# Decoder stack with four attention kinds, Fourier mixing, gated convolution and FFNs

A Trainium2 kernel in Tile, and a series of changes to it. Each change is traced through the code, then its result is given.

The kernel keeps the residual `h` in SBUF and runs sparse attention, stick-breaking attention, Fourier and neighbourhood mixing, a gated convolution, cross attention, FFNs and a final norm over it. Weights arrive by DMA into `wr` tiles and are split by ScalarE and VectorE into a high and a low float32r part; TensorE sums three products per weight block in PSUM. `weave` fixes at build time how attention steps interleave with the projection units, using planned costs, delays, labels and a window. TensorE instructions keep the code's order under `manual_schedule`, while the scheduler orders the other engines and places every semaphore. Tiles of one tag share `bufs` slots, given out at first write.

## The inputs

The reference program's inputs, by name, type and shape:

~~~text
x: float32 [1, 256, 1024]
w_in_a: float32 [1, 1024, 4680]
w_out_a: float32 [1, 1024, 1024]
w_in_b: float32 [1, 1024, 4096]
w_out_b: float32 [1, 1024, 1024]
w_in_c: float32 [0, 1024, 4096]
w_out_c: float32 [0, 1024, 1024]
lambda_q1: float32 [0, 64]
lambda_k1: float32 [0, 64]
lambda_q2: float32 [0, 64]
lambda_k2: float32 [0, 64]
subln_g: float32 [0, 128]
ln_g: float32 [2, 1024]
ln_b: float32 [2, 1024]
mem_2: float32 [1, 256, 1024]
mem_norm_g_2: float32 [1024]
mix_norm_g_2: float32 [2, 1024]
w_in_ab_2: float32 [1, 1024, 2048]
rpb_2: float32 [1, 4, 15, 31]
w_out_ab_2: float32 [1, 1024, 1024]
w_in_c_2: float32 [1, 1024, 3072]
conv_c_2: float32 [1, 3, 1024]
w_out_c_2: float32 [1, 1024, 1024]
xa_norm_g_2: float32 [2, 1024]
xa_wq_2: float32 [2, 1024, 1024]
xa_wkv_2: float32 [2, 1024, 2048]
xa_wo_2: float32 [2, 1024, 1024]
ffn_norm_g_2: float32 [2, 1024]
ffn_w_up_2: float32 [2, 1024, 4096]
ffn_conv_w_2: float32 [2, 3, 2048]
ffn_conv_b_2: float32 [2, 2048]
ffn_w_down_2: float32 [2, 2048, 1024]
final_norm_g_2: float32 [1024]
~~~

## The kernel

This version passes the check below.

~~~python
from contextlib import ExitStack
import numpy as np
import concourse.bass as bass
import concourse.tile as tile
from concourse import mybir
from concourse._compat import with_exitstack
F32 = mybir.dt.float32
F32R = mybir.dt.float32r
AF = mybir.ActivationFunctionType
OP = mybir.AluOpType
AX = mybir.AxisListType
S = 256
D = 1024
KT = D // 128
HEADS = 16
ALPHA = 4.0 ** 0.25
NEG = -1e30
OUT_OF_REACH = -3.0e38
TAKEN = -3.3e38
COLS = {}
_n = 0
for _name, _w in (("mem", 8), ("mix0", 8), ("mix1", 8), ("xa0", 8), ("xa1", 8), ("ffn0", 8), ("ffn1", 8),
                  ("conv_c", 24), ("conv_w0", 48), ("conv_w1", 48), ("conv_b0", 16), ("conv_b1", 16)):
    COLS[_name] = (_n, _w)
    _n += _w
N_COLS = _n
@with_exitstack
def kernel_body(ctx: ExitStack, tc: tile.TileContext, I, out, dbg=None):
    nc = tc.nc
    V, A, T, G = nc.vector, nc.scalar, nc.tensor, nc.gpsimd
    const = ctx.enter_context(tc.tile_pool(name="const", bufs=1))
    hpool = ctx.enter_context(tc.tile_pool(name="hpool", bufs=1))
    big = ctx.enter_context(tc.tile_pool(name="big", bufs=11))
    wrp = ctx.enter_context(tc.tile_pool(name="wrp", bufs=3))
    whp = ctx.enter_context(tc.tile_pool(name="whp", bufs=6))
    wlp = ctx.enter_context(tc.tile_pool(name="wlp", bufs=6))
    sm = ctx.enter_context(tc.tile_pool(name="sm", bufs=3))
    tiny = ctx.enter_context(tc.tile_pool(name="tiny", bufs=6))
    psum = ctx.enter_context(tc.tile_pool(name="psum", bufs=1, space=bass.MemoryType.PSUM))
    ctx.enter_context(tc.manual_schedule(engines={mybir.EngineType.PE}))
    def b8(name, shape, dt=F32):
        return big.tile(shape, dt, tag="b8", name=name)
    def ps_proj(shape):
        return psum.tile(shape, F32, tag="pj", name="pj", bufs=4)
    def ps_logit(shape):
        return psum.tile(shape, F32, tag="lg", name="lg", bufs=2)
    def ps_trans(shape):
        return psum.tile(shape, F32, tag="tp", name="tp", bufs=1)
    def ps_out(shape):
        return psum.tile(shape, F32, tag="po", name="po", bufs=1)
    def s1(name, shape, dt=F32):
        return sm.tile(shape, dt, tag="s1", name=name, bufs=3)
    def s15(name, shape, dt=F32):
        return sm.tile(shape, dt, tag="s15", name=name, bufs=6)
    def s2(name, shape, dt=F32):
        return sm.tile(shape, dt, tag="s2", name=name, bufs=6)
    def s25(name, shape, dt=F32):
        return sm.tile(shape, dt, tag="s25", name=name, bufs=2)
    h = hpool.tile([128, 2, D], F32, name="h")
    xr = I["x"].rearrange("(t p) d -> p t d", p=128)
    def load_x(t):
        for c in range(2):
            nc.sync.dma_start(h[:, t, c * 512:c * 512 + 512], xr[:, t, c * 512:c * 512 + 512])
    load_x(0)
    ident = const.tile([128, 128], F32, name="ident")
    nc.scalar.dma_start(ident, I["ident"])
    rope = const.tile([128, 2, 2, 2, 32], F32, name="rope")
    nc.scalar.dma_start(rope, I["rope"].rearrange("(t p) a b c -> p t a b c", p=128))
    cols = const.tile([128, N_COLS], F32, name="cols")
    nc.scalar.dma_start(cols, I["cols"])
    bmask = const.tile([128, 128], F32, name="bmask")
    nc.scalar.dma_start(bmask, I["bmask"])
    half = const.tile([128, 1], F32, name="half")
    V.memset(half, -0.5)
    ones = const.tile([128, 256], F32, name="ones")
    V.memset(ones, 1.0)
    def col(name, i):
        o, w = COLS[name]
        return cols[:, o + i:o + i + 1]
    def wview(name):
        return I[name].rearrange("(k p) n -> p k n", p=128)
    loaded = {}
    hold = []
    def load(key, parts=1):
        if key is None or key in loaded:
            return
        name, k0, k, c0, c1 = key
        n = c1 - c0
        raw = wrp.tile([128, k, n], F32, tag="wr", name="wr")
        for a in range(0, k, k // parts):
            nc.sync.dma_start(raw[:, a:a + k // parts], wview(name)[:, k0 + a:k0 + a + k // parts, c0:c1])
        step = k // 2
        hs, ls = [], []
        with ExitStack() as behind:
            for ins in hold:
                behind.enter_context(tc.issue_after(ins.ins))
            for a in range(0, k, step):
                hi = whp.tile([128, step, n], F32R, tag="wh", name="wh")
                lo = wlp.tile([128, step, n], F32R, tag="wl", name="wl")
                A.activation(hi, raw[:, a:a + step], AF.Copy)
                V.tensor_tensor(lo, raw[:, a:a + step], hi.bitcast(F32), OP.subtract)
                hs.append(hi)
                ls.append(lo)
        every = slice(None)
        loaded[key] = ((lambda i, cs=every: hs[i // step][:, i % step, cs]),
                       (lambda i, cs=every: ls[i // step][:, i % step, cs]))
    def weight(key):
        load(key)
        return loaded.pop(key)
    def split(hi, lo, src):
        a = A.activation(hi, src, AF.Copy)
        return a, V.tensor_tensor(lo, src, hi.bitcast(F32), OP.subtract)
    class Unit:
        def __init__(self, cost, go, key=None, label=None):
            self.cost, self.go, self.key, self.label = cost, go, key, label
    def ahead(units, i, then):
        for u in units[i + 1:]:
            if u.key is not None:
                return load(u.key)
        load(then)
    def first_key(units):
        return next((u.key for u in units if u.key is not None), None)
    def run(units, then=None):
        for i, u in enumerate(units):
            load(u.key)
            ahead(units, i, then)
            u.go()
    def weave(main, *lanes, pace=0, window=2, then=None):
        now, seen = 0.0, {}
        pos = [[0] * len(jobs) for jobs in lanes]
        ready = [[0.0] * len(jobs) for jobs in lanes]
        last0 = [-1e9] * len(lanes)
        def due(n, j):
            jobs, at = lanes[n], pos[n]
            i = at[j]
            if i == len(jobs[j]) or (j and at[j - 1] <= i and at[j - 1] < len(jobs[j - 1])):
                return None
            if i == 0 and j >= window and at[j - window] < 2 and len(jobs[j - window]) > 1:
                return None
            f, c, d, lab = jobs[j][i]
            if lab is not None and lab not in seen:
                return None
            r = ready[n][j] + d
            if lab is not None:
                r = max(r, seen[lab] + 1500)
            if i == 0:
                r = max(r, last0[n] + pace)
            return r
        def step(force=False):
            nonlocal now
            best = None
            for n, jobs in enumerate(lanes):
                for j in range(len(jobs)):
                    r = due(n, j)
                    if r is not None and (force or r <= now):
                        key = (r,) if force else (-pos[n][j], r)
                        if best is None or key < best[0]:
                            best = (key, n, j, r)
            if best is None:
                return False
            _, n, j, r = best
            f, c, d, lab = lanes[n][j][pos[n][j]]
            f()
            now = max(now, r)
            if pos[n][j] == 0:
                last0[n] = now
            now += c
            pos[n][j] += 1
            ready[n][j] = now
            return True
        for i, u in enumerate(main):
            load(u.key)
            ahead(main, i, then)
            u.go()
            now += u.cost
            if u.label is not None:
                seen[u.label] = now
            step()
        while step(True):
            pass
    def label(units, name):
        units[-1].label = name
        return units
    def proj_t(name, n0, xT, evac):
        xh, xl = xT
        st = {}
        key = (name, 0, KT, n0, n0 + 256)
        def begin():
            st["w"] = weight(key)
            st["ps"] = ps_proj([128, 2, 256])
        def part(f, ks, lo):
            fs = slice(f * 128, f * 128 + 128)
            (wh, wl), ps = st["w"], st["ps"]
            for k in ks:
                if lo:
                    T.matmul(ps[:, f], wl(k, fs), xh[:, k], start=False, stop=(k == KT - 1))
                else:
                    T.matmul(ps[:, f], wh(k, fs), xh[:, k], start=(k == 0), stop=False)
                    T.matmul(ps[:, f], wh(k, fs), xl[:, k], start=False, stop=False)
        def unit(i):
            f, j = divmod(i, 3)
            def go():
                if i == 0:
                    begin()
                part(f, range(KT) if j == 2 else range(4 * j, 4 * j + 4), j == 2)
                if i == 5:
                    evac(st["ps"])
            return go
        return [Unit(870, unit(i), key if i == 0 else None) for i in range(6)]
    def proj_x(name, pieces, xT, evac, kc=4):
        xh, xl = xT
        c0, c1 = pieces[0][0], pieces[-1][1]
        st = {}
        def unit(k0, t, pi, j):
            a, b = pieces[pi]
            cs = slice(a - c0, b - c0)
            ts = slice(t * 128, t * 128 + 128)
            begin = t == 0 and pi == 0 and j == 0
            key = (name, k0, kc, c0, c1)
            def go():
                if begin:
                    if k0 == 0:
                        st["b"] = [[ps_proj([128, d - c]) for (c, d) in pieces] for _ in range(2)]
                    st["w"] = weight(key)
                wh, wl = st["w"]
                o = st["b"][t][pi]
                hk = kc // 2
                for k in range(kc) if j == 2 else range(j * hk, j * hk + hk):
                    if j < 2:
                        T.matmul(o, xh[:, k0 + k, ts], wh(k, cs), start=(k0 + k == 0), stop=False)
                        T.matmul(o, xl[:, k0 + k, ts], wh(k, cs), start=False, stop=False)
                    else:
                        T.matmul(o, xh[:, k0 + k, ts], wl(k, cs), start=False, stop=(k0 + k == KT - 1))
                if k0 + kc == KT and pi == len(pieces) - 1 and j == 2:
                    evac(t, st["b"][t])
            return Unit(kc * (b - a) * 0.422, go, key if begin else None)
        return [unit(k0, t, pi, j) for k0 in range(0, KT, kc) for t in range(2) for pi in range(len(pieces)) for j in range(3)]
    def proj_out(wname, xT, groups):
        xh, xl = xT
        st = {"b": {}, "w": {}}
        res = []
        for gi, k0 in enumerate(groups):
            first, end = gi == 0, gi == len(groups) - 1
            order = [(t, c) for t in range(2) for c in range(2)] if end else [(t, c) for c in range(2) for t in range(2)]
            def unit(t, c, j, k0=k0, first=first, end=end):
                ts = slice(t * 128, t * 128 + 128)
                key = (wname, k0, 4, c * 512, c * 512 + 512) if t == 0 and j == 0 else None
                def go():
                    if key:
                        st["w"][c] = weight(key)
                    if first and j == 0:
                        st["b"][t, c] = ps_proj([128, 512])
                    wh, wl = st["w"][c]
                    o = st["b"][t, c]
                    for k in range(4) if j == 2 else range(2 * j, 2 * j + 2):
                        if j == 2:
                            T.matmul(o, xh(k0 + k, ts), wl(k), start=False, stop=(end and k == 3))
                        else:
                            T.matmul(o, xh(k0 + k, ts), wh(k), start=(first and k == 0), stop=False)
                            T.matmul(o, xl(k0 + k, ts), wh(k), start=False, stop=False)
                return Unit(860, go, key)
            res.append([unit(t, c, j) for t, c in order for j in range(3)])
        return res, st["b"]
    def power(var):
        r = tiny.tile([128, 1], F32, name="rstd")
        G.tensor_tensor(r, var, half, OP.pow)
        return r
    def sumsq(src, ssq, c):
        junk = s2("junk", [128, 512])
        return A.activation(junk, src[:, c * 512:c * 512 + 512], AF.Square, scale=1.0 / 32.0, accum_out=ssq[:, c:c + 1])
    def rms_r(ssq):
        v = tiny.tile([128, 1], F32, name="ms")
        V.tensor_scalar(v, ssq[:, 0:1], ssq[:, 1:2], 1e-6, op0=OP.add, op1=OP.add)
        return power(v)
    def trans_half(xT, s, t, q, gname):
        xh, xl = xT
        ts = slice(t * 128, t * 128 + 128)
        ps = ps_logit([128, 4, 128])
        for i in range(4):
            k = 4 * q + i
            T.transpose(ps[:, i], s[:, k * 128:k * 128 + 128], ident)
        if gname is None:
            ks = slice(4 * q, 4 * q + 4)
            ends = split(xh[:, ks, ts], xl[:, ks, ts], ps)
        else:
            for i in range(4):
                k = 4 * q + i
                a = A.activation(xh[:, k, ts], ps[:, i], AF.Copy, scale=col(gname, k))
                v = V.scalar_tensor_tensor(xl[:, k, ts], ps[:, i], col(gname, k), xh[:, k, ts].bitcast(F32),
                                           op0=OP.mult, op1=OP.subtract)
            ends = (a, v)
        return ends
    def new_xT():
        return b8("xh", [128, KT, 256], F32R), b8("xl", [128, KT, 256], F32R)
    def add_rms(bank, t, gname=None):
        ssq = tiny.tile([128, 2], F32, name="ssq")
        for c in range(2):
            cs = slice(c * 512, c * 512 + 512)
            V.tensor_tensor(h[:, t, cs], bank[t, c], h[:, t, cs], OP.add)
            q = sumsq(h[:, t], ssq, c)
        return rms_r(ssq), q
    def scaled(dst, src, r):
        for c in range(2):
            cs = slice(c * 512, c * 512 + 512)
            i = V.tensor_scalar(dst[:, cs], src[:, cs], r, None, op0=OP.mult)
        return i
    def add_ln(bank, t, layer, gb):
        st = tiny.tile([128, 2, 6], F32, name="bnst")
        for c in range(2):
            cs = slice(c * 512, c * 512 + 512)
            V.scalar_tensor_tensor(h[:, t, cs], h[:, t, cs], ALPHA, bank[t, c], op0=OP.mult, op1=OP.add)
            V.bn_stats(st[:, c], h[:, t, cs])
        mv = tiny.tile([128, 2], F32, name="mv")
        V.bn_aggr(mv, st)
        ve = tiny.tile([128, 1], F32, name="ms")
        V.tensor_scalar(ve, mv[:, 1:2], 1e-5, None, op0=OP.add)
        r = power(ve)
        for c in range(2):
            cs = slice(c * 512, c * 512 + 512)
            V.scalar_tensor_tensor(h[:, t, cs], h[:, t, cs], mv[:, 0:1], gb[:, 0, cs], op0=OP.subtract, op1=OP.mult)
            i = V.scalar_tensor_tensor(h[:, t, cs], h[:, t, cs], r, gb[:, 1, cs], op0=OP.mult, op1=OP.add)
        return i
    def ln_params(layer):
        gb = b8("lngb", [128, 2, D])
        for i, nm in enumerate(("ln_g", "ln_b")):
            src = I[nm]
            nc.scalar.dma_start(gb[:, i], bass.AP(tensor=src.tensor, offset=src.offset + layer * D, ap=[[0, 128], [1, D]]))
        return gb
    def boundary(last, bank, gname, fill, then, ln=None):
        xT = new_xT()
        gb = ln_params(ln) if ln is not None else None
        xn = b8("xn", [128, 2, D]) if gname is not None else None
        src = {}
        nxt, then = then, first_key(fill) or then
        def norm(t):
            if ln is not None:
                i = add_ln(bank, t, ln, gb)
                if gname is None:
                    src[t] = h[:, t]
                    return [i]
                ssq = tiny.tile([128, 2], F32, name="ssq")
                for c in range(2):
                    q = sumsq(h[:, t], ssq, c)
                r = rms_r(ssq)
            else:
                r, q = add_rms(bank, t)
            src[t] = xn[:, t]
            return [scaled(xn[:, t], h[:, t], r), q]
        def transposes(t):
            for q in range(2):
                ends = trans_half(xT, src[t], t, q, gname)
            return ends
        run(last[:6], then)
        hold[:] = norm(0)
        if ln is None:
            run(last[6:10])
            transposes(0)
            run(last[10:])
            hold[:] = norm(1)
            cut = min(5, len(fill))
            run(fill[:cut], first_key(fill[cut:]) or nxt)
        else:
            run(last[6:])
            hold[:] = norm(1)
            first, cut = len(fill) // 3, (5 * len(fill)) // 6
            run(fill[:first], first_key(fill[first:]) or nxt)
            transposes(0)
            run(fill[first:cut], first_key(fill[cut:]) or nxt)
        ends = transposes(1)
        run(fill[cut:], nxt)
        hold[:] = ends
        return xT
    def dump(n):
        if dbg is not None and dbg == n:
            nc.sync.dma_start(out.rearrange("(t p) d -> p t d", p=128), h)
            return True
        return False
    KV = {}
    def memory():
        mem = b8("mem", [128, 2, D])
        nc.sync.dma_start(mem, I["mem"].rearrange("(t p) d -> p t d", p=128))
        xT = KV["m"] = (b8("mh", [128, KT, 256], F32R), b8("ml", [128, KT, 256], F32R))
        steps = []
        for t in range(2):
            ssq = tiny.tile([128, 2], F32, name="ssq")
            for c in range(2):
                sumsq(mem[:, t], ssq, c)
            s = mem[:, t]
            scaled(s, s, rms_r(ssq))
            for q in range(2):
                steps.append((lambda s=s, t=t, q=q: trans_half(xT, s, t, q, "mem"), 450, 14000 if not steps else 4000, None))
        return steps
    def kv_units(layer):
        w = f"xa_wkv{layer}"
        def lazily(us, part, nm, shape):
            f = us[0].go
            def first():
                KV[layer, part] = b8(nm, shape)
                f()
            us[0].go = first
            return us
        us = []
        for i in range(4):
            def evac(ps, i=i):
                A.activation(KV[layer, "k"][:, 2 * i:2 * i + 2], ps, AF.Copy)
            us.append(proj_t(w, i * 256, KV["m"], evac))
        lazily(us[0], "k", "kmT", [128, KT, 256])
        vs = []
        for i in range(4):
            def evac(t, bk, i=i):
                A.activation(KV[layer, "v"][:, t, i * 256:i * 256 + 256], bk[0], AF.Copy)
            vs.append(proj_x(w, [(D + i * 256, D + i * 256 + 256)], KV["m"], evac, kc=KT))
        lazily(vs[0], "v", "vm", [128, 2, D])
        return us + vs
    filler = []
    def fill(n):
        return sum((filler.pop(0) for _ in range(min(n, len(filler)))), [])
    def rotate(dst, ps, t, nh):
        v = ps.rearrange("p (h a d) -> p h a d", a=2, d=32)
        tmp = s2("ropet", [128, nh, 2, 32])
        c = rope[:, t, 0][:, None].to_broadcast([128, nh, 2, 32])
        s = rope[:, t, 1][:, None].to_broadcast([128, nh, 2, 32])
        d = dst.rearrange("p (h a d) -> p h a d", a=2, d=32)
        V.tensor_tensor(d, v, c, OP.mult)
        V.tensor_tensor(tmp, v[:, :, ::-1], s, OP.mult)
        V.tensor_tensor(d, d, tmp, OP.add)
    def heads_T(dstT, f0, src, t, nf):
        ps = ps_trans([128, nf, 128])
        for i in range(nf):
            T.transpose(ps[:, i], src[:, i * 128:i * 128 + 128], ident)
        A.activation(dstT[:, f0:f0 + nf, t * 128:t * 128 + 128], ps, AF.Copy)
    SEGS = ((0, 0, 128), (1, 128, 256))
    def head_steps(weights_of, qT, kT, v, sg, gate, oh, ol):
        st = {}
        def logits(hd):
            pb, f = (hd % 2) * 64, hd // 2
            ps = ps_logit([128, 384])
            T.matmul(ps[:, 0:128], qT[pb:pb + 64, f, 0:128], kT[pb:pb + 64, f, 0:128], start=True, stop=True)
            T.matmul(ps[:, 128:384], qT[pb:pb + 64, f, 128:256], kT[pb:pb + 64, f, 0:256], start=True, stop=True)
            st["P", hd] = weights_of(ps)
        def trans(hd):
            P = st.pop(("P", hd))
            pt_ps = ps_trans([128, 384])
            for i in range(3):
                T.transpose(pt_ps[:, i * 128:i * 128 + 128], P[:, i * 128:i * 128 + 128], ident)
            pt = st["pt", hd] = s15("pt", [128, 384])
            A.activation(pt, pt_ps, AF.Copy)
        def values(hd):
            pt = st.pop(("pt", hd))
            if hd % 2 == 0:
                st["po"] = ps_out([128, 256])
            po = st["po"]
            pb, f = (hd % 2) * 64, hd // 2
            hs = slice(hd * 64, hd * 64 + 64)
            T.matmul(po[pb:pb + 64, 0:256], v[:, 0, hs], pt[:, 0:256], start=True, stop=False)
            T.matmul(po[pb:pb + 64, 128:256], v[:, 1, hs], pt[:, 256:384], start=False, stop=True)
            if hd % 2 == 1:
                og = s1("og", [128, 256])
                if gate == 1.0:
                    V.tensor_tensor(og, po, sg[:, f], OP.mult)
                else:
                    V.scalar_tensor_tensor(og, po, gate, sg[:, f], op0=OP.mult, op1=OP.mult)
                split(oh[:, f], ol[:, f], og)
        return logits, trans, values
    def chains(steps, heads, after, after_v, costs, wait):
        logits, trans, values = steps
        return [[(lambda i=i: logits(i), costs[0], 0, after(i)), (lambda i=i: trans(i), costs[1], wait, None),
                 (lambda i=i: values(i), costs[2], 2500, after_v(i))] for i in range(heads)]
    def layer_a(xT):
        w = "w_in_a"
        qiT = b8("qiT", [128, 4, 256])
        kiT = s1("kiT", [128, 256])
        wi = const.tile([128, 2, 8], F32, name="wi")
        irots = {}
        def idx_evac(t, bk):
            raw = s25("iraw", [128, 584])
            A.activation(raw[:, :292], bk[0], AF.Copy)
            A.activation(raw[:, 292:], bk[1], AF.Copy)
            V.tensor_scalar(wi[:, t], raw[:, 512:520], 8.0 ** -0.5, None, op0=OP.mult)
            rot = irots[t] = s25("irot", [128, 640])
            rotate(rot[:, :512], raw[:, :512], t, 8)
            rotate(rot[:, 512:576], raw[:, 520:584], t, 1)
            V.tensor_copy(rot[:, 576:640], rot[:, 512:576])
        def idx_T(t):
            heads_T(qiT, 0, irots[t][:, :512], t, 4)
            heads_T(kiT[:, None], 0, irots[t][:, 512:640], t, 1)
        mask = const.tile([128, 384], F32, name="amask")
        acc = mask
        def score(hd):
            pb, f = (hd % 2) * 64, hd // 2
            ps = ps_logit([128, 384])
            for t, o, n in SEGS:
                T.matmul(ps[:, o:o + n], qiT[pb:pb + 64, f, t * 128:t * 128 + 128], kiT[pb:pb + 64, 0:n], start=True, stop=True)
            rel = s15("lgs", [128, 384])
            A.activation(rel, ps, AF.Relu, scale=0.125)
            for t, o, n in SEGS:
                if hd == 0:
                    V.tensor_scalar(acc[:, o:o + n], rel[:, o:o + n], wi[:, t, 0:1], None, op0=OP.mult)
                else:
                    V.scalar_tensor_tensor(acc[:, o:o + n], rel[:, o:o + n], wi[:, t, hd:hd + 1], acc[:, o:o + n],
                                           op0=OP.mult, op1=OP.add)
            if hd == 7:
                V.memset(acc[0:64, 64:128], OUT_OF_REACH)
                V.memset(acc[0:64, 128 + 192:128 + 256], OUT_OF_REACH)
                for r in range(8):
                    for t, o, n in SEGS:
                        m8 = tiny.tile([128, 8], F32, name="m8")
                        V.max(m8, acc[:, o:o + n])
                        V.match_replace(acc[:, o:o + n], m8, acc[:, o:o + n], TAKEN)
                V.tensor_scalar(mask, acc, TAKEN, NEG, op0=OP.is_gt, op1=OP.mult)
        qT = b8("qT", [128, KT, 256])
        kT = b8("kT", [128, KT, 256])
        v = b8("v", [128, 2, D])
        sg = b8("sg", [128, KT, 256])
        oh = b8("oh", [128, KT, 256], F32R)
        ol = b8("ol", [128, KT, 256], F32R)
        rots = {}
        def qk_half(nm, base, c):
            def evac(t, bk):
                rot = rots[nm, c, t] = s2("rot", [128, 512])
                rotate(rot, bk[0], t, 8)
            return proj_x(w, [(base + c * 512, base + c * 512 + 512)], xT, evac)
        def qk_T(nm, c, units):
            dst = qT if nm == "q" else kT
            tr = [Unit(440, lambda t=t: heads_T(dst, 4 * c, rots.pop((nm, c, t)), t, 4)) for t in range(2)]
            return units[:6] + [tr[0]] + units[6:8] + label([tr[1]], (nm, c)) + units[8:]
        def v_half(c):
            def evac(t, bk):
                A.activation(v[:, t, c * 512:c * 512 + 512], bk[0], AF.Copy)
            return proj_x(w, [(2048 + c * 512, 2048 + c * 512 + 512)], xT, evac)
        def g_piece(i):
            def evac(ps):
                e = s2("sige", [128, 2, 256])
                A.activation(e, ps, AF.Tanh, scale=0.5)
                V.scalar_tensor_tensor(sg[:, 2 * i:2 * i + 2], e, 1.0, ps, op0=OP.add, op1=OP.mult)
            return label(proj_t(w, 3072 + i * 256, xT, evac), ("g", i))
        def weights_of(ps):
            lg = s15("lgs", [128, 384])
            mx = tiny.tile([128, 2], F32, name="mx")
            for t, o, n in SEGS:
                V.tensor_tensor_reduce(out=lg[:, o:o + n], in0=ps[:, o:o + n], in1=mask[:, o:o + n], scale=1.0,
                                       scalar=-3e38, op0=OP.add, op1=OP.max, accum_out=mx[:, t:t + 1])
            nm = tiny.tile([128, 2], F32, name="nm")
            V.tensor_scalar(nm, mx, -0.125, None, op0=OP.mult)
            P = s15("P", [128, 384])
            sums = tiny.tile([128, 2], F32, name="sums")
            for t, o, n in SEGS:
                A.activation(P[:, o:o + n], lg[:, o:o + n], AF.Exp, bias=nm[:, t:t + 1], scale=0.125,
                             accum_out=sums[:, t:t + 1])
            rec = tiny.tile([128, 2], F32, name="rec")
            V.reciprocal(rec, sums)
            for t, o, n in SEGS:
                V.tensor_scalar(P[:, o:o + n], P[:, o:o + n], rec[:, t:t + 1], None, op0=OP.mult)
            return P
        early = g_piece(0) + g_piece(1) + v_half(0) + qk_half("k", 1024, 0) + qk_T("k", 0, qk_half("q", 0, 0))
        idx = proj_x(w, [(4096, 4388), (4388, 4680)], xT, idx_evac, kc=2)
        for t in range(2):
            for q in range(2):
                trans_half(xT, h[:, t], t, q, None)
            run(idx[6 * t:6 * t + 6], first_key(idx[12:]))
        run(idx[12:], first_key(early))
        jobs = [[(lambda t=t: idx_T(t), 550, 5500 + 1000 * t, None)] for t in range(2)] + [[(lambda i=i: score(i), 650, 1500 if i == 0 else 0, None)] for i in range(8)]
        weave(early, jobs, then=(w, 0, 4, 1536, 2048))
        groups, bank = proj_out("w_out_a", (lambda k, ts: oh[:, k, ts], lambda k, ts: ol[:, k, ts]), (0, 4))
        jobs = chains(head_steps(weights_of, qT, kT, v, sg, 0.5, oh, ol), HEADS,
                      lambda i: ("q", i // 8), lambda i: ("g", i // 4) if i >= 8 else None, (650, 330, 350), 6500)
        main = (qk_T("q", 0, qk_half("k", 1024, 1)) + qk_T("k", 1, qk_half("q", 0, 1)) + qk_T("q", 1, v_half(1))
                + g_piece(2) + g_piece(3))
        mem = memory()
        filler.extend(kv_units(0))
        main += fill(2) + groups[0]
        weave(main, jobs, [mem], pace=3700, window=3, then=first_key(groups[1]))
        return groups[1], bank
    def layer_b(xT):
        w = "w_in_b"
        qT = b8("qT", [128, KT, 256])
        kT = b8("kT", [128, KT, 256])
        v = b8("v", [128, 2, D])
        sg = b8("sg", [128, KT, 256])
        oh = b8("oh", [128, KT, 256], F32R)
        ol = b8("ol", [128, KT, 256], F32R)
        def qk_piece(nm, i):
            dst, base = (qT, 0) if nm == "q" else (kT, 1024)
            def evac(ps):
                A.activation(dst[:, 2 * i:2 * i + 2], ps, AF.Copy)
            return label(proj_t(w, base + i * 256, xT, evac), (nm, i))
        def v_half(c):
            def evac(t, bk):
                A.activation(v[:, t, c * 512:c * 512 + 512], bk[0], AF.Copy)
            return proj_x(w, [(2048 + c * 512, 2048 + c * 512 + 512)], xT, evac)
        def g_piece(i):
            def evac(ps):
                e = s2("sige", [128, 2, 256])
                A.activation(e, ps, AF.Sigmoid)
                V.tensor_tensor(sg[:, 2 * i:2 * i + 2], ps, e, OP.mult)
            return label(proj_t(w, 3072 + i * 256, xT, evac), ("g", i))
        def weights_of(ps):
            for o in (0, 256):
                V.tensor_tensor(ps[:, o:o + 128], ps[:, o:o + 128], bmask, OP.add)
            beta = s15("P", [128, 384])
            u = s15("lgs", [128, 384])
            A.activation(u, ps, AF.Sigmoid, scale=-0.125)
            A.activation(beta, ps, AF.Sigmoid, scale=0.125)
            for t, o, n in SEGS:
                r = u[:, o:o + n][:, ::-1]
                V.tensor_tensor_scan(r, r, ones[:, :n], 1.0, OP.mult, OP.mult)
            for t, o, n in SEGS:
                V.tensor_tensor(beta[:, o:o + n - 1], beta[:, o:o + n - 1], u[:, o + 1:o + n], OP.mult)
            return beta
        groups, bank = proj_out("w_out_b", (lambda k, ts: oh[:, k, ts], lambda k, ts: ol[:, k, ts]), (0, 4))
        jobs = chains(head_steps(weights_of, qT, kT, v, sg, 1.0, oh, ol), HEADS,
                      lambda i: ("q", i // 4), lambda i: ("g", i // 4), (650, 330, 350), 6500)
        main = qk_piece("k", 0) + qk_piece("q", 0) + v_half(0)
        main += qk_piece("k", 1) + qk_piece("q", 1) + g_piece(0) + g_piece(1)
        main += qk_piece("k", 2) + qk_piece("q", 2) + qk_piece("k", 3) + qk_piece("q", 3)
        main += v_half(1) + g_piece(2) + g_piece(3) + groups[0]
        weave(main, jobs, pace=3700, window=3, then=first_key(groups[1]))
        return groups[1], bank
    def softmax(ps, scale, bias=None):
        mx = tiny.tile([128, 2], F32, name="mx")
        if bias is not None:
            lg = s2("lg2", [128, 2, 256])
            V.scalar_tensor_tensor(lg, ps, scale, bias, op0=OP.mult, op1=OP.add)
            scale = 1.0
        else:
            lg = ps
        V.tensor_reduce(mx, lg, AX.X, OP.max)
        nm = tiny.tile([128, 2], F32, name="nm")
        V.tensor_scalar(nm, mx, -scale, None, op0=OP.mult)
        P = s2("P2", [128, 2, 256])
        sums = tiny.tile([128, 2], F32, name="sums")
        for t in range(2):
            A.activation(P[:, t], lg[:, t], AF.Exp, bias=nm[:, t:t + 1], scale=scale, accum_out=sums[:, t:t + 1])
        rec = tiny.tile([128, 2], F32, name="rec")
        V.reciprocal(rec, sums)
        for t in range(2):
            V.tensor_scalar(P[:, t], P[:, t], rec[:, t:t + 1], None, op0=OP.mult)
        return P
    def trans_P(P):
        pt_ps = ps_trans([128, 2, 256])
        for t in range(2):
            for k in range(2):
                T.transpose(pt_ps[:, k, t * 128:t * 128 + 128], P[:, t, k * 128:k * 128 + 128], ident)
        pt = s2("pt2", [128, 2, 256])
        A.activation(pt, pt_ps, AF.Copy)
        return pt
    def mix0(xT):
        w = "w_in_ab"
        dft_s = b8("dft_s", [128, 2, 2, 129])
        nc.scalar.dma_start(dft_s, I["dft_s"].rearrange("a (t p) s -> p a t s", p=128))
        dft_d = s1("dft_d", [128, 2, 128])
        nc.scalar.dma_start(dft_d, I["dft_d"].rearrange("a p d -> p a d"))
        oh = b8("oh", [128, KT, 256], F32R)
        ol = b8("ol", [128, KT, 256], F32R)
        qk = b8("naqk", [128, 8, 256])
        zv = b8("zv", [128, 8, 256])
        zf = zv[:, 0:4]
        v = zv[:, 4:8].rearrange("p (t a) b -> p t (a b)", t=2)
        st = {}
        biases = {}
        def load_bias(hd):
            biases[hd] = s2("nab", [128, 2, 256])
            nc.sync.dma_start(biases[hd], I["na_bias"][hd].rearrange("(t p) k -> p t k", p=128))
        load_bias(0)
        load_bias(1)
        def qk_piece(i):
            def evac(ps):
                A.activation(qk[:, 2 * i:2 * i + 2], ps, AF.Copy)
            return label(proj_t(w, 512 + i * 256, xT, evac), ("qk", i))
        def z_piece(i):
            def evac(ps):
                A.activation(zf[:, 2 * i:2 * i + 2], ps, AF.Copy)
            return label(proj_t(w, i * 256, xT, evac), ("z", i))
        def v_all():
            def evac(t, bk):
                A.activation(v[:, t], bk[0], AF.Copy)
            return label(proj_x(w, [(1536, 2048)], xT, evac), "v")
        def logits(hd):
            ps = ps_logit([128, 2, 256])
            for t in range(2):
                T.matmul(ps[:, t], qk[:, hd, t * 128:t * 128 + 128], qk[:, 4 + hd], start=True, stop=True)
            st["P", hd] = softmax(ps, 128.0 ** -0.5, biases.pop(hd))
            if hd < 2:
                load_bias(hd + 2)
        def trans(hd):
            st["pt", hd] = trans_P(st.pop(("P", hd)))
        def values(hd):
            pt = st.pop(("pt", hd))
            po = ps_out([128, 256])
            for k in range(2):
                T.matmul(po, v[:, k, hd * 128:hd * 128 + 128], pt[:, k], start=(k == 0), stop=(k == 1))
            og = s1("og", [128, 256])
            V.tensor_copy(og, po)
            split(oh[:, 4 + hd], ol[:, 4 + hd], og)
        def four1(g):
            z = st["z", g] = s2("zcs", [128, 2, 256])
            ps = ps_logit([128, 2, 256])
            for t in range(2):
                T.matmul(ps[:, t], zf[:, g, t * 128:t * 128 + 128], dft_d.rearrange("p a d -> p (a d)"), start=True, stop=True)
            A.activation(z, ps, AF.Copy)
        def four2(g):
            z = st.pop(("z", g))
            po = ps_out([128, 2, 256])
            for a in range(2):
                for t in range(2):
                    T.matmul(po[:, a, 0:129], z[:, t, a * 128:a * 128 + 128], dft_s[:, a, t], start=(t == 0), stop=(t == 1))
            og = s1("og", [128, 256])
            scale = float((256.0 * 128.0) ** -0.5)
            odd = s1("odd", [128, 127])
            V.tensor_scalar(odd, po[:, 1, 1:128], scale, None, op0=OP.mult)
            V.scalar_tensor_tensor(og[:, 1:128], po[:, 0, 1:128], scale, odd, op0=OP.mult, op1=OP.add)
            V.scalar_tensor_tensor(og[:, 129:256][:, ::-1], po[:, 0, 1:128], scale, odd, op0=OP.mult, op1=OP.subtract)
            V.tensor_scalar(og[:, 0:129:128], po[:, 0, 0:129:128], scale, None, op0=OP.mult)
            split(oh[:, g], ol[:, g], og)
        groups, bank = proj_out("w_out_ab", (lambda k, ts: oh[:, k, ts], lambda k, ts: ol[:, k, ts]), (4, 0))
        jobs = chains((logits, trans, values), 4, lambda i: ("qk", 2 + i // 2), lambda i: "v", (860, 440, 860), 5500)
        fourier = [[(lambda g=g: four1(g), 860, 0, ("z", 1)), (lambda g=g: four2(g), 870, 1500, None)] for g in range(4)]
        main = qk_piece(0) + qk_piece(2) + v_all() + qk_piece(1) + qk_piece(3) + z_piece(0) + z_piece(1) + groups[0]
        weave(main, jobs, fourier, then=first_key(groups[1]))
        return groups[1], bank
    def conv3(dst, src, w0, w1, w2, b=None):
        if b is None:
            V.tensor_scalar(dst, src, w1, None, op0=OP.mult)
        else:
            V.tensor_scalar(dst, src, w1, b, op0=OP.mult, op1=OP.add)
        V.scalar_tensor_tensor(dst[:, 1:256], src[:, 0:255], w0, dst[:, 1:256], op0=OP.mult, op1=OP.add)
        V.scalar_tensor_tensor(dst[:, 0:255], src[:, 1:256], w2, dst[:, 0:255], op0=OP.mult, op1=OP.add)
    def mix1(xT):
        w = "w_in_c"
        oh = b8("oh", [128, KT, 256], F32R)
        ol = b8("ol", [128, KT, 256], F32R)
        cs, ys = {}, {}
        units = []
        def piece(i):
            def gate_c(ps):
                cs[i] = s2("gc", [128, 2, 256])
                A.activation(cs[i], ps, AF.Copy)
            def conv(ps):
                c = cs.pop(i)
                y = ys[i] = s2("cy", [128, 2, 256])
                V.tensor_tensor(c, ps, c, OP.mult)
                for j in range(2):
                    f = 2 * i + j
                    conv3(y[:, j], c[:, j], col("conv_c", f), col("conv_c", 8 + f), col("conv_c", 16 + f))
            def gate_b(ps):
                y = ys.pop(i)
                V.tensor_tensor(y, ps, y, OP.mult)
                split(oh[:, 2 * i:2 * i + 2], ol[:, 2 * i:2 * i + 2], y)
            return proj_t(w, 1024 + i * 256, xT, gate_c) + proj_t(w, 2048 + i * 256, xT, conv) + proj_t(w, i * 256, xT, gate_b)
        for i in range(4):
            units += piece(i)
        groups, bank = proj_out("w_out_c", (lambda k, ts: oh[:, k, ts], lambda k, ts: ol[:, k, ts]), (0, 4))
        run(units + groups[0], first_key(groups[1]))
        return groups[1], bank
    def cross(layer, xT):
        w = f"xa_wq{layer}"
        kT, v = KV[layer, "k"], KV[layer, "v"]
        qT = b8("qT", [128, KT, 256])
        oh = b8("oh", [128, KT, 256], F32R)
        ol = b8("ol", [128, KT, 256], F32R)
        st = {}
        def q_piece(hd):
            def evac(ps):
                A.activation(qT[:, 2 * hd:2 * hd + 2], ps, AF.Copy)
            return label(proj_t(w, hd * 256, xT, evac), hd)
        def logits(hd):
            ps = ps_logit([128, 2, 256])
            for t in range(2):
                for k in range(2):
                    T.matmul(ps[:, t], qT[:, 2 * hd + k, t * 128:t * 128 + 128], kT[:, 2 * hd + k], start=(k == 0), stop=(k == 1))
            st["P", hd] = softmax(ps, 1.0 / 16.0)
        def trans(hd):
            st["pt", hd] = trans_P(st.pop(("P", hd)))
        def values(hd):
            pt = st.pop(("pt", hd))
            po = ps_out([128, 2, 256])
            for j in range(2):
                for k in range(2):
                    T.matmul(po[:, j], v[:, k, hd * 256 + j * 128:hd * 256 + j * 128 + 128], pt[:, k], start=(k == 0), stop=(k == 1))
            og = s2("og2", [128, 2, 256])
            V.tensor_copy(og, po)
            split(oh[:, 2 * hd:2 * hd + 2], ol[:, 2 * hd:2 * hd + 2], og)
        groups, bank = proj_out(f"xa_wo{layer}", (lambda k, ts: oh[:, k, ts], lambda k, ts: ol[:, k, ts]), (0, 4))
        jobs = chains((logits, trans, values), 4, lambda i: i, lambda i: None, (1720, 440, 1720), 5000)
        weave(q_piece(0) + q_piece(1) + q_piece(2) + q_piece(3) + groups[0], jobs, then=first_key(groups[1]))
        return groups[1], bank
    def ffn(layer, xT):
        w = f"ffn_w_up{layer}"
        hid = [[b8("hh", [128, KT, 256], F32R), b8("hl", [128, KT, 256], F32R)] for _ in range(2)]
        ys = {}
        units = []
        def piece(i):
            def conv(ps):
                y = ys[i] = s2("cy", [128, 2, 256])
                for j in range(2):
                    f = 2 * i + j
                    conv3(y[:, j], ps[:, j], col(f"conv_w{layer}", f), col(f"conv_w{layer}", 16 + f),
                          col(f"conv_w{layer}", 32 + f), col(f"conv_b{layer}", f))
                A.activation(y, y, AF.Gelu)
            def gate(ps):
                y = ys.pop(i)
                V.tensor_tensor(y, ps, y, OP.mult)
                hh, hl = hid[i // 4]
                s = slice(2 * i % 8, 2 * i % 8 + 2)
                split(hh[:, s], hl[:, s], y)
            return proj_t(w, 2048 + i * 256, xT, conv) + proj_t(w, i * 256, xT, gate)
        for i in range(8):
            units += piece(i)
        groups, bank = proj_out(f"ffn_w_down{layer}",
                                (lambda k, ts: hid[k // 8][0][:, k % 8, ts], lambda k, ts: hid[k // 8][1][:, k % 8, ts]),
                                (0, 4, 8, 12))
        for g in groups[:-1]:
            units += g
        run(units, first_key(groups[-1]))
        return groups[-1], bank
    def final(last, bank):
        fg = b8("fg", [128, D])
        src = I["final_g"]
        nc.scalar.dma_start(fg, bass.AP(tensor=src.tensor, offset=src.offset, ap=[[0, 128], [1, D]]))
        o = out.rearrange("(t p) d -> p t d", p=128)
        ys = b8("ys", [128, 2, D])
        for t in range(2):
            run(last[6 * t:6 * t + 6])
            r, _ = add_rms(bank, t)
            for c in range(2):
                cs = slice(c * 512, c * 512 + 512)
                V.tensor_tensor(ys[:, t, cs], h[:, t, cs], fg[:, cs], OP.mult)
            V.tensor_scalar(ys[:, t, :512], ys[:, t, :512], r, None, op0=OP.mult)
            nc.sync.dma_start(o[:, t, :512], ys[:, t, :512])
            A.activation(ys[:, t, 512:], ys[:, t, 512:], AF.Copy, scale=r)
            nc.scalar.dma_start(o[:, t, 512:], ys[:, t, 512:])
    xT = new_xT()
    load(("w_in_a", 0, 2, 4096, 4680), 2)
    load_x(1)
    last, bank = layer_a(xT)
    xT = boundary(last, bank, None, fill(2), ("w_in_b", 0, KT, 1024, 1280), ln=0)
    if dump(1):
        return
    last, bank = layer_b(xT)
    xT = boundary(last, bank, "mix0", fill(3), ("w_in_ab", 0, KT, 512, 768), ln=1)
    if dump(2):
        return
    last, bank = mix0(xT)
    filler.extend(kv_units(1))
    xT = boundary(last, bank, "xa0", fill(2), ("xa_wq0", 0, KT, 0, 256))
    if dump(3):
        return
    last, bank = cross(0, xT)
    xT = boundary(last, bank, "ffn0", fill(2), ("ffn_w_up0", 0, KT, 2048, 2304))
    if dump(4):
        return
    last, bank = ffn(0, xT)
    xT = boundary(last, bank, "mix1", fill(2), ("w_in_c", 0, KT, 1024, 1280))
    if dump(5):
        return
    last, bank = mix1(xT)
    xT = boundary(last, bank, "xa1", fill(8), ("xa_wq1", 0, KT, 0, 256))
    if dump(6):
        return
    last, bank = cross(1, xT)
    xT = boundary(last, bank, "ffn1", [], ("ffn_w_up1", 0, KT, 2048, 2304))
    if dump(7):
        return
    last, bank = ffn(1, xT)
    final(last, bank)
def _constants():
    f = np.float32
    inv = (f(1.0) / (f(10000.0) ** (np.arange(0, 64, 2, dtype=f) / f(64)))).astype(f)
    ang = np.arange(S, dtype=f)[:, None] * inv[None, :]
    c, s = np.cos(ang), np.sin(ang)
    rope = np.stack([np.stack([c, c], 1), np.stack([-s, s], 1)], 1).astype(f)
    ns, nd = np.arange(S), np.arange(128)
    ps = 2.0 * np.pi * ((ns[:, None] * ns[None, :]) % S) / S
    pd = 2.0 * np.pi * ((nd[:, None] * nd[None, :]) % 128) / 128
    dft_s = np.stack([np.cos(ps), np.sin(ps)])[:, :, :129].astype(f)
    dft_d = np.stack([np.cos(pd), -np.sin(pd)]).astype(f)
    q = np.arange(128)
    bmask = np.where(q[None, :] < q[:, None], f(0), f(NEG)).astype(f)
    i, cq = np.arange(S)[:, None] // 64, np.arange(S)[:, None] % 64
    r, ck = np.arange(S)[None, :] // 64, np.arange(S)[None, :] % 64
    start = np.clip(cq - 8, 0, 48)
    inside = (ck >= start) & (ck < start + 16)
    place = np.where(inside, (r - i + 7) * 32 + (ck - cq + 15), 31)
    return {"ident": np.eye(128, dtype=f), "rope": rope, "dft_s": dft_s, "dft_d": dft_d, "bmask": bmask}, place
def _arrays(inputs):
    a = {k: np.asarray(v) for k, v in inputs.items()}
    consts, place = _constants()
    per = lambda v: v.reshape(-1, 128).T
    parts = [a["mem_norm_g_2"], a["mix_norm_g_2"][0], a["mix_norm_g_2"][1], a["xa_norm_g_2"][0], a["xa_norm_g_2"][1],
             a["ffn_norm_g_2"][0], a["ffn_norm_g_2"][1], a["conv_c_2"][0], a["ffn_conv_w_2"][0], a["ffn_conv_w_2"][1],
             a["ffn_conv_b_2"][0], a["ffn_conv_b_2"][1]]
    d = {
        "x": a["x"][0], "mem": a["mem_2"][0],
        "w_in_a": a["w_in_a"][0], "w_out_a": a["w_out_a"][0], "w_in_b": a["w_in_b"][0], "w_out_b": a["w_out_b"][0],
        "ln_g": a["ln_g"], "ln_b": a["ln_b"],
        "w_in_ab": a["w_in_ab_2"][0], "w_out_ab": a["w_out_ab_2"][0], "w_in_c": a["w_in_c_2"][0], "w_out_c": a["w_out_c_2"][0],
        "final_g": a["final_norm_g_2"],
        "cols": np.concatenate([per(p) for p in parts], axis=1),
        "na_bias": np.pad(a["rpb_2"][0], ((0, 0), (0, 0), (0, 1)), constant_values=NEG).reshape(4, -1)[:, place],
    }
    for i in range(2):
        for n in ("xa_wq", "xa_wkv", "xa_wo", "ffn_w_up", "ffn_w_down"):
            d[f"{n}{i}"] = a[f"{n}_2"][i]
    d.update(consts)
    return {k: np.ascontiguousarray(v) for k, v in d.items()}
def kernel(**inputs):
    import concourse.bacc as _bacc
    from concourse.bass_utils import run_bass_kernel_spmd as _run
    nc = _bacc.Bacc("TRN2", target_bir_lowering=False, num_devices=1)
    arrays = {f"in_{k}_dram": v for k, v in _arrays(inputs).items()}
    ins = {k[3:-5]: nc.dram_tensor(k, v.shape, mybir.dt.from_np(v.dtype), kind="ExternalInput").ap()
           for k, v in arrays.items()}
    out = nc.dram_tensor("out_0_dram", (S, D), F32, kind="ExternalOutput").ap()
    with tile.TileContext(nc) as tc:
        kernel_body(tc, ins, out)
    r = _run(nc, [arrays], core_ids=[0])
    return r.results[0]["out_0_dram"].reshape(1, S, D)
~~~

## The check

Each version is built for the chip and then run in the instruction-level simulator with its race detector on. The run must end, and the outputs must be finite and agree with the reference within bounds. A version can fail by a data race (a PSUM bank conflict among them), a semaphore race, a deadlock, NaN or inf, wrong values, a read of memory that it has not written, or a refusal by the build. The simulator fills memory that was never written with NaN and refuses most reads of bytes that still belong to an earlier tile. Tile gives a tile its slot at its first write; tiles of one tag take their slots in the order in which the code first writes them, while other ready work may be reordered; a deadlock over slots is found when the kernel is built.

## Change 1, to the kernel above

~~~diff
--- before.py
+++ after.py
@@ -646,7 +646,7 @@
         return pt
     def mix0(xT):
         w = "w_in_ab"
-        dft_s = b8("dft_s", [128, 2, 2, 129])
+        dft_s = b8("dft_s", [128, 2, 2, 256])
         nc.scalar.dma_start(dft_s, I["dft_s"].rearrange("a (t p) s -> p a t s", p=128))
         dft_d = s1("dft_d", [128, 2, 128])
         nc.scalar.dma_start(dft_d, I["dft_d"].rearrange("a p d -> p a d"))
@@ -824,11 +824,8 @@
             r, _ = add_rms(bank, t)
             for c in range(2):
                 cs = slice(c * 512, c * 512 + 512)
-                V.tensor_tensor(ys[:, t, cs], h[:, t, cs], fg[:, cs], OP.mult)
-            V.tensor_scalar(ys[:, t, :512], ys[:, t, :512], r, None, op0=OP.mult)
-            nc.sync.dma_start(o[:, t, :512], ys[:, t, :512])
-            A.activation(ys[:, t, 512:], ys[:, t, 512:], AF.Copy, scale=r)
-            nc.scalar.dma_start(o[:, t, 512:], ys[:, t, 512:])
+                V.scalar_tensor_tensor(ys[:, t, cs], h[:, t, cs], r, fg[:, cs], op0=OP.mult, op1=OP.mult)
+                nc.sync.dma_start(o[:, t, cs], ys[:, t, cs])
     xT = new_xT()
     load(("w_in_a", 0, 2, 4096, 4680), 2)
     load_x(1)
@@ -872,7 +869,7 @@
     ns, nd = np.arange(S), np.arange(128)
     ps = 2.0 * np.pi * ((ns[:, None] * ns[None, :]) % S) / S
     pd = 2.0 * np.pi * ((nd[:, None] * nd[None, :]) % 128) / 128
-    dft_s = np.stack([np.cos(ps), np.sin(ps)])[:, :, :129].astype(f)
+    dft_s = np.stack([np.cos(ps), np.sin(ps)]).astype(f)
     dft_d = np.stack([np.cos(pd), -np.sin(pd)]).astype(f)
     q = np.arange(128)
     bmask = np.where(q[None, :] < q[:, None], f(0), f(NEG)).astype(f)
~~~

The change stores all 256 columns of the `dft_s` constant and widens its tile to match, and it makes `final` apply `r` and `fg` in one instruction per half and store both halves from the sync queue. Two things are to be checked: whether each store in `final` reads a finished half of `ys`, and whether `dft_s[:, a, t]` has as many columns as `po[:, a, 0:129]` in `four2`.

In `final`, `V.scalar_tensor_tensor(ys[:, t, cs], h[:, t, cs], r, fg[:, cs], op0=OP.mult, op1=OP.mult)` is the only writer of its 512 columns of `ys`. The next line, `nc.sync.dma_start(o[:, t, cs], ys[:, t, cs])`, reads exactly those columns. The scheduler records that read after write and makes the store wait for the instruction. The four pairs of `t` and `c` touch disjoint bytes, so each store takes a finished half.

The constant now has shape (2, 256, 256). The tile is `[128, 2, 2, 256]`, so its DMA has matching shapes, and `dft_s[:, a, t]` is a view of 256 columns.

In `four2` that view is the moving operand of a matmul whose destination is still `po[:, a, 0:129]`. The Trainium skill's page "TensorE: Matmul & The Clock Gate" gives a matmul as `lhsT.T @ rhs`, so the output has as many columns as `rhs`. Here `rhs` has 256 and the destination has 129. The first matmul of `four2(0)`, issued by a `step` of `weave`, is malformed, and the build refuses it.

Verdict: the build refuses it.

Result: the version was refused by the build.

~~~text
AssertionError: matmul output free dimension mismatch: expected 256 (rhs free dimension), but got 129
  line 178, in weave: step()
  line 163, in step: f()
  line 717, in <lambda>: fourier = [[(lambda g=g: four1(g), 860, 0, ("z", 1)), (lambda g=g: four2(g), 870, 1500, None)] for g in range(4)]
  line 706, in four2: T.matmul(po[:, a, 0:129], z[:, t, a * 128:a * 128 + 128], dft_s[:, a, t], start=(t == 0), stop=(t == 1))
~~~

## Change 2, to the kernel above

~~~diff
--- before.py
+++ after.py
@@ -388,7 +388,7 @@
             s = mem[:, t]
             scaled(s, s, rms_r(ssq))
             for q in range(2):
-                steps.append((lambda s=s, t=t, q=q: trans_half(xT, s, t, q, "mem"), 450, 14000 if not steps else 4000, None))
+                steps.append((lambda s=s, t=t, q=q: trans_half(xT, s, t, q, "mem"), 450, 30000 if not steps else 5000, None))
         return steps
     def kv_units(layer):
         w = f"xa_wkv{layer}"
@@ -481,9 +481,11 @@
             rotate(rot[:, :512], raw[:, :512], t, 8)
             rotate(rot[:, 512:576], raw[:, 520:584], t, 1)
             V.tensor_copy(rot[:, 576:640], rot[:, 512:576])
-        def idx_T(t):
-            heads_T(qiT, 0, irots[t][:, :512], t, 4)
-            heads_T(kiT[:, None], 0, irots[t][:, 512:640], t, 1)
+        def idx_T(t, part):
+            if part == 0:
+                heads_T(qiT, 0, irots[t][:, :512], t, 4)
+            else:
+                heads_T(kiT[:, None], 0, irots[t][:, 512:640], t, 1)
         mask = const.tile([128, 384], F32, name="amask")
         acc = mask
         def score(hd):
@@ -559,7 +561,7 @@
                 trans_half(xT, h[:, t], t, q, None)
             run(idx[6 * t:6 * t + 6], first_key(idx[12:]))
         run(idx[12:], first_key(early))
-        jobs = [[(lambda t=t: idx_T(t), 550, 5500 + 1000 * t, None)] for t in range(2)] + [[(lambda i=i: score(i), 650, 1500 if i == 0 else 0, None)] for i in range(8)]
+        jobs = [[(lambda t=t: idx_T(t, 0), 440, 4500 + 1500 * t, None), (lambda t=t: idx_T(t, 1), 110, 1000, None)] for t in range(2)] + [[(lambda i=i: score(i), 650, 1500 if i == 0 else 0, None)] for i in range(8)]
         weave(early, jobs, then=(w, 0, 4, 1536, 2048))
         groups, bank = proj_out("w_out_a", (lambda k, ts: oh[:, k, ts], lambda k, ts: ol[:, k, ts]), (0, 4))
         jobs = chains(head_steps(weights_of, qT, kT, v, sg, 0.5, oh, ol), HEADS,
~~~

The change splits `idx_T` into two `weave` steps, one for `qiT` and one for `kiT`, with new delays, and starts the `memory` transposes later. Two things are to be checked: whether both halves of `kiT` are written before `score(0)` reads them, and whether the PE order lets `irots[0]` give up its `s25` slot before a transpose needs `irots[1]`.

`score(0)` is chain 2 of its `weave`, and the window holds it until chain 0 has issued both steps. Units of `g_piece` cost 870, with one `step` after each. `idx_T(0, 0)`, due at 4500, follows unit six at 5220 and leaves `now` at 5660. At 6530, after unit seven, `idx_T(0, 1)` is due only at 6660, but `idx_T(1, 0)` was due at 6000 and goes. `idx_T(0, 1)` follows unit eight. After unit nine `idx_T(1, 1)` beats `score(0)` by `-pos[n][j]`. Both halves of `kiT` are written first.

The PE keeps this order, so it transposes `irots[1][:, :512]` before `irots[0][:, 512:640]`. Tag `s25` has two slots. One holds `irots[0]` until `idx_T(0, 1)`. The other, freed by the first `iraw`, holds the second `iraw`.

The first write of `irots[1]`, in `rotate`, reads that second `iraw`, which cannot be released before it. So `irots[1]` waits for `irots[0]`, which waits for `idx_T(0, 1)`, which stands on the PE behind `idx_T(1, 0)`, which waits for `irots[1]`. The circle closes: a deadlock.

Verdict: it deadlocks.

Result: the version deadlocked.

~~~text
DeadlockException: Deadlock detected!
Tile irot_310 (needed by I-312, InstTensorTensor from kernel.py::424) is waiting for a slot of tag 's25' of pool 'sm' (bufs=2); all of that tag's slots are held by iraw_306, irot_284.
Tile wh_607 (needed by I-609, InstActivation from kernel.py::100) is waiting for a slot of tag 'wh' (without tag= or offset=, a tile's tag is its name) of pool 'whp' (bufs=6); all of that tag's slots are held by wh_322, wh_326, wh_390, wh_394, wh_485, wh_489.
Tile wr_721 (needed by I-722, InstDMACopy from kernel.py::91) is waiting for a slot of tag 'wr' (without tag= or offset=, a tile's tag is its name) of pool 'wrp' (bufs=3); all of that tag's slots are held by wr_605, wr_641, wr_677.
If the tiles on a line above must be live at the same time, raise bufs= for their tag or give some of them another tag.
[cut]
~~~

## Change 3, to the kernel above

~~~diff
--- before.py
+++ after.py
@@ -700,17 +700,14 @@
             A.activation(z, ps, AF.Copy)
         def four2(g):
             z = st.pop(("z", g))
-            po = ps_out([128, 2, 256])
-            for a in range(2):
-                for t in range(2):
-                    T.matmul(po[:, a, 0:129], z[:, t, a * 128:a * 128 + 128], dft_s[:, a, t], start=(t == 0), stop=(t == 1))
+            po = ps_out([128, 256])
+            n = 0
+            for t in range(2):
+                for a in range(2):
+                    T.matmul(po, z[:, t, a * 128:a * 128 + 128], dft_s[:, a, t], start=(n == 0), stop=(n == 3))
+                    n += 1
             og = s1("og", [128, 256])
-            scale = float((256.0 * 128.0) ** -0.5)
-            odd = s1("odd", [128, 127])
-            V.tensor_scalar(odd, po[:, 1, 1:128], scale, None, op0=OP.mult)
-            V.scalar_tensor_tensor(og[:, 1:128], po[:, 0, 1:128], scale, odd, op0=OP.mult, op1=OP.add)
-            V.scalar_tensor_tensor(og[:, 129:256][:, ::-1], po[:, 0, 1:128], scale, odd, op0=OP.mult, op1=OP.subtract)
-            V.tensor_scalar(og[:, 0:129:128], po[:, 0, 0:129:128], scale, None, op0=OP.mult)
+            V.tensor_scalar(og, po, float((256.0 * 128.0) ** -0.5), None, op0=OP.mult)
             split(oh[:, g], ol[:, g], og)
         groups, bank = proj_out("w_out_ab", (lambda k, ts: oh[:, k, ts], lambda k, ts: ol[:, k, ts]), (4, 0))
         jobs = chains((logits, trans, values), 4, lambda i: ("qk", 2 + i // 2), lambda i: "v", (860, 440, 860), 5500)
~~~

The change makes `four2` accumulate its four matmuls into one 256-column `po` and scale that straight into `og`, in place of two 129-column sums combined by symmetry. Two things are to be checked: whether `dft_s[:, a, t]` supplies a column for every column of `po`, and whether one sum over `a` and `t` has the signs that `dft_d` and the former combination give.

The constant still ends in `[:, :, :129]` and the tile is still `[128, 2, 2, 129]`, so the load in `mix0` matches. `dft_s[:, a, t]` is therefore 129 columns wide. The new line is `T.matmul(po, z[:, t, a * 128:a * 128 + 128], dft_s[:, a, t], start=(n == 0), stop=(n == 3))`, with `po = ps_out([128, 256])`. A matmul makes one output column per column of its moving operand, so 129 columns are offered to a destination of 256. Columns 129 to 255 have no source. The first matmul of `four2(0)`, called from `weave`, is refused by the build.

The signs are right. `dft_d` holds the cosine and minus the sine, so `z` for `a = 1` already carries the minus of cos·cos − sin·sin, and a plain sum over `a` and `t` is the real part. The former code agrees: it added `odd` for columns 1 to 127. It subtracted `odd` for the mirrored columns, where the sine over positions changes sign. Only the width decides, and the kernel does not build.

Verdict: the build refuses it.

Result: the version was refused by the build.

~~~text
AssertionError: matmul output free dimension mismatch: expected 129 (rhs free dimension), but got 256
  line 178, in weave: step()
  line 163, in step: f()
  line 714, in <lambda>: fourier = [[(lambda g=g: four1(g), 860, 0, ("z", 1)), (lambda g=g: four2(g), 870, 1500, None)] for g in range(4)]
  line 707, in four2: T.matmul(po, z[:, t, a * 128:a * 128 + 128], dft_s[:, a, t], start=(n == 0), stop=(n == 3))
~~~

## Change 4, to the kernel above

~~~diff
--- before.py
+++ after.py
@@ -646,7 +646,7 @@
         return pt
     def mix0(xT):
         w = "w_in_ab"
-        dft_s = b8("dft_s", [128, 2, 2, 129])
+        dft_s = b8("dft_s", [128, 2, 2, 256])
         nc.scalar.dma_start(dft_s, I["dft_s"].rearrange("a (t p) s -> p a t s", p=128))
         dft_d = s1("dft_d", [128, 2, 128])
         nc.scalar.dma_start(dft_d, I["dft_d"].rearrange("a p d -> p a d"))
@@ -700,21 +700,18 @@
             A.activation(z, ps, AF.Copy)
         def four2(g):
             z = st.pop(("z", g))
-            po = ps_out([128, 2, 256])
-            for a in range(2):
-                for t in range(2):
-                    T.matmul(po[:, a, 0:129], z[:, t, a * 128:a * 128 + 128], dft_s[:, a, t], start=(t == 0), stop=(t == 1))
+            po = ps_out([128, 256])
+            n = 0
+            for t in range(2):
+                for a in range(2):
+                    T.matmul(po, z[:, t, a * 128:a * 128 + 128], dft_s[:, a, t], start=(n == 0), stop=(n == 3))
+                    n += 1
             og = s1("og", [128, 256])
-            scale = float((256.0 * 128.0) ** -0.5)
-            odd = s1("odd", [128, 127])
-            V.tensor_scalar(odd, po[:, 1, 1:128], scale, None, op0=OP.mult)
-            V.scalar_tensor_tensor(og[:, 1:128], po[:, 0, 1:128], scale, odd, op0=OP.mult, op1=OP.add)
-            V.scalar_tensor_tensor(og[:, 129:256][:, ::-1], po[:, 0, 1:128], scale, odd, op0=OP.mult, op1=OP.subtract)
-            V.tensor_scalar(og[:, 0:129:128], po[:, 0, 0:129:128], scale, None, op0=OP.mult)
+            V.tensor_scalar(og, po, float((256.0 * 128.0) ** -0.5), None, op0=OP.mult)
             split(oh[:, g], ol[:, g], og)
         groups, bank = proj_out("w_out_ab", (lambda k, ts: oh[:, k, ts], lambda k, ts: ol[:, k, ts]), (4, 0))
         jobs = chains((logits, trans, values), 4, lambda i: ("qk", 2 + i // 2), lambda i: "v", (860, 440, 860), 5500)
-        fourier = [[(lambda g=g: four1(g), 860, 0, ("z", 1)), (lambda g=g: four2(g), 870, 1500, None)] for g in range(4)]
+        fourier = [[(lambda g=g: four1(g), 860, 0, ("z", 1)), (lambda g=g: four2(g), 1720, 1500, None)] for g in range(4)]
         main = qk_piece(0) + qk_piece(2) + v_all() + qk_piece(1) + qk_piece(3) + z_piece(0) + z_piece(1) + groups[0]
         weave(main, jobs, fourier, then=first_key(groups[1]))
         return groups[1], bank
@@ -824,11 +821,8 @@
             r, _ = add_rms(bank, t)
             for c in range(2):
                 cs = slice(c * 512, c * 512 + 512)
-                V.tensor_tensor(ys[:, t, cs], h[:, t, cs], fg[:, cs], OP.mult)
-            V.tensor_scalar(ys[:, t, :512], ys[:, t, :512], r, None, op0=OP.mult)
-            nc.sync.dma_start(o[:, t, :512], ys[:, t, :512])
-            A.activation(ys[:, t, 512:], ys[:, t, 512:], AF.Copy, scale=r)
-            nc.scalar.dma_start(o[:, t, 512:], ys[:, t, 512:])
+                V.scalar_tensor_tensor(ys[:, t, cs], h[:, t, cs], r, fg[:, cs], op0=OP.mult, op1=OP.mult)
+                nc.sync.dma_start(o[:, t, cs], ys[:, t, cs])
     xT = new_xT()
     load(("w_in_a", 0, 2, 4096, 4680), 2)
     load_x(1)
@@ -872,7 +866,7 @@
     ns, nd = np.arange(S), np.arange(128)
     ps = 2.0 * np.pi * ((ns[:, None] * ns[None, :]) % S) / S
     pd = 2.0 * np.pi * ((nd[:, None] * nd[None, :]) % 128) / 128
-    dft_s = np.stack([np.cos(ps), np.sin(ps)])[:, :, :129].astype(f)
+    dft_s = np.stack([np.cos(ps), np.sin(ps)]).astype(f)
     dft_d = np.stack([np.cos(pd), -np.sin(pd)]).astype(f)
     q = np.arange(128)
     bmask = np.where(q[None, :] < q[:, None], f(0), f(NEG)).astype(f)
~~~

The change widens `dft_s` to 256 columns, sums `four2` in one `po` group at a planned cost of 1720, and fuses the scaling in `final`, storing from the sync queue. Two things are to be checked: whether the `dft_s` constant, its tile and `po` agree in width and sign, and whether the PE order from `weave` lets the `s1` and `s2` tiles of `mix0` get their slots.

The constant is (2, 256, 256), its rearranged source is `[128, 2, 2, 256]`, and the tile has that shape, within a `b8` slot. `dft_s[:, a, t]` and `po` both have 256 columns. `start=(n == 0)` opens one group and three matmuls add to it; the Trainium skill's page "PSUM — Partial Sum Buffer" says those after the first accumulate where it set the bits. `dft_d` carries −sin, so the sum is cos·cos − sin·sin. The full sine table changes sign past column 128 by itself, which is what the subtraction of `odd` supplied.

In `s1`, `dft_d` holds one of three slots until `four1(3)`. Each `og` is written and split within one step, so in the code's order at most two are live.

In `s2`, the peak comes at `trans(0)` and `trans(1)`, while `values` waits for `"v"`: two `nab` tiles plus at most three of `P2` and `pt2`, so at most five of six. Heads 2 and 3 start after `values(1)`, and `four1(0)` after `values(3)`; the window then allows two `zcs`. The 1720 only moves `now`. In PE order every tile finds a slot. In `final`, each store reads only the half that the instruction above it writes.

Verdict: it passes the check.

Result: the version passed the check.

## Change 5, to the kernel above

~~~diff
--- before.py
+++ after.py
@@ -388,7 +388,7 @@
             s = mem[:, t]
             scaled(s, s, rms_r(ssq))
             for q in range(2):
-                steps.append((lambda s=s, t=t, q=q: trans_half(xT, s, t, q, "mem"), 450, 14000 if not steps else 4000, None))
+                steps.append((lambda s=s, t=t, q=q: trans_half(xT, s, t, q, "mem"), 450, 30000 if not steps else 5000, None))
         return steps
     def kv_units(layer):
         w = f"xa_wkv{layer}"
~~~

The change raises the planned delay of the first `memory` transpose step from 14000 to 30000 and of the later ones from 4000 to 5000. Two things are to be checked: whether all four `trans_half` steps precede the first `kv_units(0)` matmul on `KV["m"]` in PE order, and whether `mem`, `mh` and `ml` get and release their `b8` slots without waiting on later PE work.

`main` has 54 units before `fill(2)`: three `qk_T` groups of 14 and two `g_piece` lists of 6. The first `kv_units(0)` matmul is in unit 55, and one `step` follows every unit. After unit 31 `now` is 30385, and `trans(3)`, at a higher position, goes first. After unit 32 the first memory step, due at 30000, beats `logits(5)`, due at 30492. Each later step falls due 5000 after its predecessor ends, and `-pos[n][j]` favours it over fresh `logits`. They follow units 37, 42 and 47. The PE keeps this order, so `KV["m"]` is complete before unit 55.

`b8` has 11 slots. `qiT` is last read by `score(7)`, in the earlier `weave`. When `mh` and `ml` are first written, the live tiles are `xh`, `xl`, `kT`, `v`, `sg`, `qT`, `oh`, `ol`, `mem`, `mh` and `ml`: exactly 11.

The next `b8` tile is `kmT`, first written by the `evac` at the end of unit 60. `mem` has its last reader in the step after unit 47, `xl` its last at unit 53 and `xh` its last at unit 54. All lie earlier in PE order, so no slot waits on later PE work.

Verdict: it passes the check.

Result: the version passed the check.
